# A change to a kernel

A Trainium2 kernel in raw Bass. Each change is traced through the code before it is run; then its result is given, and at the end why.

## The inputs

From the reference program:

~~~python
D_MODEL = 2048
BATCH = 1
SEQ = 256
DEPTH = 1
DEC_BATCH = 8
DEC_SEQ = 1
PAST_LEN = 2048
PAGE_SIZE = 128
N_MEM = 256
CHUNK = 128
GMLP_GROUPS = 6
GMLP_GROUP_DIM = 128
GMLP_WIDTH = GMLP_GROUPS * GMLP_GROUP_DIM
POOL_WINDOWS = (2, 4, 8, 16)
POOL_GROUPS = len(POOL_WINDOWS)
POOL_GROUP_DIM = 192
POOL_WIDTH = POOL_GROUPS * POOL_GROUP_DIM
POOL_STATE = max(POOL_WINDOWS) - 1
XA_HEADS = 4
XA_HEAD_DIM = 128
XA_WIDTH = XA_HEADS * XA_HEAD_DIM
N_BRANCHES = 3
IN_WIDTH = 2 * GMLP_WIDTH + POOL_WIDTH + XA_WIDTH + N_BRANCHES * D_MODEL
SPLITS = (GMLP_WIDTH, 2 * GMLP_WIDTH, 2 * GMLP_WIDTH + POOL_WIDTH,
          2 * GMLP_WIDTH + POOL_WIDTH + XA_WIDTH)
N_EXPERT_GROUPS = 4
EXPERTS_PER_GROUP = 8
N_EXPERTS = N_EXPERT_GROUPS * EXPERTS_PER_GROUP
TOP_K = 2
D_EXPERT = 512
EPS = 1e-6
kernel_name = "hybrid_gmlp_pool_memxattn_hmoe_step"
_drawn_inputs = setup_inputs
def setup_inputs(seed: int = 0) -> dict:
    key = jax.random.key(seed)
    ks = iter(jax.random.split(key, 48))
    f32 = jnp.float32
    def nrm(shape, scale):
        return jax.random.normal(next(ks), shape, f32) * scale
    def gain(shape):
        return 1.0 + 0.05 * jax.random.normal(next(ks), shape, f32)
    G, E = N_EXPERT_GROUPS, EXPERTS_PER_GROUP
    return {
        "x_prompt": nrm((BATCH, SEQ, D_MODEL), 1.0),
        "x_sample": nrm((DEC_BATCH, DEC_SEQ, D_MODEL), 1.0),
        "mem_prompt": nrm((BATCH, N_MEM, D_MODEL), 1.0),
        "cache_mem_k": nrm((DEPTH, DEC_BATCH, N_MEM, XA_HEADS, XA_HEAD_DIM), 1.0),
        "cache_mem_v": nrm((DEPTH, DEC_BATCH, N_MEM, XA_HEADS, XA_HEAD_DIM), 1.0),
        "state_pool": nrm((DEPTH, DEC_BATCH, POOL_STATE, POOL_WIDTH), 1.0),
        "g_mix": gain((DEPTH, D_MODEL)),
        "w_in": nrm((DEPTH, D_MODEL, IN_WIDTH), D_MODEL ** -0.5),
        "ln_v_g": gain((DEPTH, GMLP_WIDTH)),
        "ln_v_b": nrm((DEPTH, GMLP_WIDTH), 0.02),
        "w_s": nrm((DEPTH, GMLP_GROUPS, CHUNK, CHUNK), CHUNK ** -0.5),
        "b_s": gain((DEPTH, GMLP_GROUPS, CHUNK)),
        "w_pool": nrm((DEPTH, POOL_GROUPS, POOL_GROUP_DIM, POOL_GROUP_DIM), POOL_GROUP_DIM ** -0.5),
        "pool_scale": gain((DEPTH, POOL_WIDTH)),
        "g_mem": gain((DEPTH, D_MODEL)),
        "w_mkv": nrm((DEPTH, D_MODEL, 2 * XA_WIDTH), D_MODEL ** -0.5),
        "w_br_a": nrm((DEPTH, GMLP_WIDTH, D_MODEL), GMLP_WIDTH ** -0.5),
        "w_br_b": nrm((DEPTH, POOL_WIDTH, D_MODEL), POOL_WIDTH ** -0.5),
        "w_br_c": nrm((DEPTH, XA_WIDTH, D_MODEL), XA_WIDTH ** -0.5),
        "w_o": nrm((DEPTH, D_MODEL, D_MODEL), D_MODEL ** -0.5),
        "g_ffn": gain((DEPTH, D_MODEL)),
        "w_rg": nrm((DEPTH, D_MODEL, G), D_MODEL ** -0.5),
        "b_rg": nrm((DEPTH, G), 0.01),
        "w_re": nrm((DEPTH, G, D_MODEL, E), D_MODEL ** -0.5),
        "b_re": nrm((DEPTH, G, E), 0.01),
        "w_gate": nrm((DEPTH, G, E, D_MODEL, D_EXPERT), D_MODEL ** -0.5),
        "w_up": nrm((DEPTH, G, E, D_MODEL, D_EXPERT), D_MODEL ** -0.5),
        "w_down": nrm((DEPTH, G, E, D_EXPERT, D_MODEL), D_EXPERT ** -0.5),
        "g_final": gain((D_MODEL,)),
    }
def setup_inputs(seed=0):
    import zlib
    import numpy as np
    out = dict(_drawn_inputs(seed))
    spreads = {}
    factors = {'ln_v_b': 2.935, 'b_re': 8.39}
    for name, (base, spread) in spreads.items():
        noise = np.random.default_rng([zlib.crc32(name.encode()), seed]).standard_normal(out[name].shape)
        drawn = base * np.exp(spread * noise) if base else spread * noise
        out[name] = __import__('jax').numpy.asarray(drawn.astype(out[name].dtype))
    for name, factor in factors.items():
        out[name] = (out[name] * factor).astype(out[name].dtype)
    return out
~~~

## The kernel

This version passes the check below. Parts that the changes do not touch are left out, as marked.

~~~python
import concourse.bass as bass
from concourse import mybir
from contextlib import ExitStack
F32 = mybir.dt.float32
F32R = mybir.dt.float32r
BF16 = mybir.dt.bfloat16
I32 = mybir.dt.int32
ALU = mybir.AluOpType
ACT = mybir.ActivationFunctionType
AX = mybir.AxisListType
P = 128
D = 2048
# ... lines 13 to 24 left out
NG, NE = 4, 8
NX = NG * NE
# ... lines 27 to 29 left out
CAP = 32
TINY = 2.0 ** -126
EPR = 4
ROUNDS = NX // EPR
CHUNK = 4096
# ... lines 35 to 39 left out
PIECES = 2
# ... lines 41 to 63 left out
def _span(count):
    global _n
    _n += count
    return _n - count
# ... lines 68 to 86 left out
A_E = _n
# ... lines 88 to 94 left out
ACC = ((0, P, 0, P), (0, P, P, P), (S0, S0 + TS, TP - S0, S0 + TS))
# ... lines 96 to 101 left out
POOL_AT = {kk: i for i, kk in enumerate((k, kb) for k, ks in enumerate(POOL_IN) for kb in ks)}
N_PB = len(POOL_AT)
def branch_kernel(nc, io, outs):
# ... lines 105 to 108 left out
    with ctx:
        def sb(name, n, dt=F32):
            return ctx.enter_context(nc.sbuf_tensor(name, [P, n], dt))
        def sem(name):
            return ctx.enter_context(nc.semaphore(name))
# ... lines 114 to 120 left out
        npass_i = sb("npass_i", 1, I32)
        bank = [ctx.enter_context(nc.psum_tensor(f"bank{i}", [P, 512], F32)) for i in range(8)]
# ... lines 123 to 230 left out
        def weights(c, jj, e, first):
            return words(c, jj * (CHUNK // 2) + e * DE, jj * (CHUNK // 2) + (e + 1) * DE, first)
# ... lines 233 to 237 left out
        beats = view(side, at, 192).rearrange("p (t i j) -> p t i j", t=3, i=NE)
        at += 192
        duel = view(side, at, 192).rearrange("p (t i j) -> p t i j", t=3, i=NE)
        at += 192
        tie = view(side, at, NE, NE)
        at += NE * NE
# ... lines 244 to 247 left out
        sel = sel4[:, 0:96].rearrange("p (t g e) -> p t g e", t=3, g=NG)
        self_ = sel4[:, 0:96].rearrange("p (t x) -> p t x", t=3)
        at += 3 * P // 2
        lg = view(side, at, 3, 36)
        at += 108
        t32 = side[:, at:at + 96].rearrange("p (t g e) -> p t g e", t=3, g=NG)
        at += 96
        r4 = [view(side, at + 12 * i, 3, NG) for i in range(3)]
        at += 36
        r8 = [view(side, at + 24 * i, 3, NE) for i in range(6)]
# ... lines 258 to 261 left out
        r1 = [view(ring, at + 3 * i, 3) for i in range(12)]
        at += 36
        thr = view(ring, at, 9)
        at += 9
        thr2 = view(ring, at, 9)
        at += 9
        npf = view(ring, at, 2)
# ... lines 269 to 271 left out
        combx = view(side, at, 3, NX + EPR)
        comb = combx[:, :, 0:NX].rearrange("p t (g e) -> p t g e", g=NG)
        at += 108
        pos = view(side, at, 3, NX + EPR)
        at += 108
        cidx = view(side, at, CAP)
        at += CAP
# ... lines 279 to 282 left out
        Pw = side[:, at:at + 384].rearrange("p (t e c) -> p t e c", t=3, e=EPR)
# ... lines 284 to 291 left out
        xgT = view(side, 0, KT, P)
        P01 = trunk[:, CHUNK + 3 * D + KT * P:].rearrange("p (t e c) -> p t e c", t=3, e=EPR)
# ... lines 294 to 299 left out
        gains, gmixc, gmemc, gffnr = view(small, 0, 60), view(small, 0, KT), view(small, 16, KT), view(small, 32, KT)
# ... lines 301 to 319 left out
        x_in, xt_in = [sem("x0_in"), sem("x1_in")], sem("xt_in")
        first_in = [sem(f"first{i}_in") for i in range(len(FIRST_PARTS))]
        first_hi, first_lo, first_used = sem("first_hi"), sem("first_lo"), sem("first_used")
        mrow_in, mem_hi_done, mem_ready, ones_ok = sem("mrow_in"), sem("mem_hi_done"), sem("mem_ready"), sem("ones_ok")
        dg0_ready, xn_done, xn_hi_done, xn_ready, kt_ready = (
            sem("dg0_ready"), sem("xn_done"), sem("xn_hi_done"), sem("xn_ready"), sem("kt_ready"))
        gcol_in, const_in, ln_in, pool_in = sem("gcol_in"), sem("const_in"), sem("ln_in"), sem("pool_w_in")
        state_in, router_in, gfin_in = sem("state_in"), sem("router_in"), sem("gfin_in")
        cache_in = [sem(f"cache{i}_in") for i in range(6)]
        kv_out, gv_out, st_out, y_out = sem("kv_out"), sem("gv_out"), sem("st_out"), sem("y_out")
        z_ready, z_done = sem("z_ready"), sem("z_done")
        aux_ready, aux_done = sem("aux_ready"), sem("aux_done")
        br_ready, merged = sem("br_ready"), sem("merged")
        id_ok, pool_chain, rc_ok = sem("id_ok"), sem("pool_chain"), sem("rc_ok")
        act_chain, dve_chain = sem("act_chain"), sem("dve_chain")
        mem_sqrt, x_sqrt, ln_var, ln_sqrt = sem("mem_sqrt"), sem("x_sqrt"), sem("ln_var"), sem("ln_sqrt")
        ss_zero = sem("ss_zero")
        ln_done, negm_ready, exp_done = sem("ln_done"), sem("negm_ready"), sem("exp_done")
        ck_used, cv_used = sem("ck_used"), sem("cv_used")
        diff_ready, pad_ok = sem("diff_ready"), sem("pad_ok")
        s_ready, dg_ready = sem("s_ready"), sem("dg_ready")
        merge_step = sem("merge_step")
        sq_blk, sq_added, h_sqrt, sq_ready, wr_ok, sq_zero, ss_ready = (
            sem("sq_blk"), sem("sq_added"), sem("h_sqrt"), sem("sq_ready"), sem("wr_ok"), sem("sq_zero"), sem("ss_ready"))
        turned, rows_in, pos_ready = sem("turned"), sem("rows_in"), sem("pos_ready")
# ... lines 345 to 351 stand in the diff
        hi_done, lo_done, br_split, br_hi_done = sem("hi_done"), sem("lo_done"), sem("br_split"), sem("br_hi_done")
        sp_step, xcol_in = sem("sp_step"), sem("xcol_in")
        lg_exp_in, lg_exp = sem("lg_exp_in"), sem("lg_exp")
        acc_ready, x_zero = sem("acc_ready"), sem("x_zero")
        tri_ok, sel_ready, np_ready = sem("tri_ok"), sem("sel_ready"), sem("np_ready")
        e_used, p_ready, p_step, silu_done, h_ready, y_ready = (
            sem("e_used"), sem("p_ready"), sem("p_step"), sem("silu_done"), sem("h_ready"), sem("y_ready"))
        sq_done, f_var, f_sqrt, f_rms = sem("sq_done"), sem("f_var"), sem("f_sqrt"), sem("f_rms")
        cidx_step, half_full, quarter_full, spread_ok = sem("cidx_step"), sem("half_full"), sem("quarter_full"), sem("spread_ok")
        tot_ready, half_used, late_half = sem("tot_ready"), sem("half_used"), sem("late_half")
        g_ready, g_taken, half0_full = sem("g_ready"), sem("g_taken"), sem("half0_full")
        first_turned, first_taken = sem("first_turned"), sem("first_taken")
        even_turned, even_taken = sem("even_turned"), sem("even_taken")
        y_final, ya_final, fin_ready, fin_sq = (
            sem("y_final"), sem("ya_final"), sem("fin_ready"), sem("fin_sq"))
        def raw_count(n, g=0):
            return g * 64 + 16 * ((N_MKV + n) // 2 + 1)
        def lo_after(n, g=0):
            return lo_done, g * (8 * PIECES) + PIECES * (N_MKV + n + 1)
        def pair_fills(q):
            return sum(16 for k in range(q + 1) if PAIR_SLOT[k] == PAIR_SLOT[q])
        def round_fills(q):
            return sum(16 for k in range(PAIRS) if PAIR_SLOT[k] == PAIR_SLOT[q])
        units_v = dense_units.rearrange("m p n -> p m n")
        chunk_v = expert_chunks.rearrange("r c p n -> p c r n")
        pair_v = expert_chunks.rearrange("r (q t) p n -> r q (t p n)", t=2).rearrange("r q (p m) -> p q r m", p=P)
        raw = [view(ring, b * KT * P, KT, P) for b in range(2)]
        def unit_load(sp, m, b):
            sp.dma_start(raw[b].rearrange("p j c -> p (j c)").unsqueeze(1), units_v[:, m, :]).then_inc(raw_full[b], 16)
        block = ctx.enter_context(nc.Block())
        @block.sync
        def _(sp):
# ... lines 384 to 387 left out
            for i, (q, n0, n1) in enumerate(FIRST_PARTS):
# ... lines 389 to 401 left out
            row = lambda a, n: a.rearrange("(o n) -> o n", o=1).to_broadcast([n, a.shape[0]])
# ... lines 403 to 407 left out
            for n in range(6 - N_MKV, N_Z + 2):
                next_unit(N_MKV + n)
                if n in (2, 3):
# ... lines 411 to 413 left out
                    if n == 3:
                        sp.dma_start(wsT, w_s_cols).then_inc(const_in, 16)
                        sp.dma_start(bs, b_s[0].rearrange("(o g) i -> o g i", o=1).to_broadcast([P, GG, P])).then_inc(const_in, 16)
# ... lines 417 to 449 left out
                if n == 15:
                    values_load(2)
                    values_load(3)
                    sp.wait_ge(aux_ready, A_SS + 1)
# ... lines 454 to 465 left out
            def words_of(c, n0, n1, round_of, signal, first=False):
                at = place(c)[1]
                src = chunk_v[:, c, round_of, n0:n1] if c // 2 == PAIRS - 1 else pair_v[:, c // 2, round_of, at + n0:at + n1]
                sp.dma_start(words(c, n0, n1, first).rearrange("p (o n) -> p o n", o=1), src).then_inc(signal, 16)
# ... lines 470 to 494 left out
            for n in range(N_OUT - 6, N_OUT + 16):
                next_unit(N_MKV + n)
                if n == N_OUT - 6:
                    sp.wait_ge(aux_done, A_PL + 6)
                    sp.dma_start(wr, router_cols).then_inc(router_in, 16)
                    sp.dma_start(lgb[:, 0:NG], row(b_rg[0], P)).then_inc(router_in, 16)
                    sp.dma_start(lgb[:, NG:36], row(b_re[0].rearrange("g e -> (g e)"), P)).then_inc(router_in, 16)
# ... lines 502 to 512 left out
            def half_load(c, half, signal):
                words_of(c, half * (CHUNK // 2), (half + 1) * (CHUNK // 2), slice(0, 1), signal, True)
            sp.wait_ge(joint_used, 1)
# ... lines 516 to 518 left out
            sp.wait_ge(joint_used, 2)
# ... lines 520 to 523 left out
            sp.wait_ge(joint_used, 3)
# ... lines 525 to 554 left out
            sp.wait_ge(np_ready, 1)
            npass = sp.value_load(npass_i[0:1, 0:1], min_val=1, max_val=9)
            with sp.Fori(0, npass) as k:
# ... lines 558 to 581 left out
                sp.nop()
# ... lines 583 to 593 left out
        def _(pool):
# ... lines 595 to 611 left out
            pool.wait_ge(aux_ready, A_SO + 1)
            nc.gpsimd.memset(hcol[:, :, T:SLOT], 0.0).then_inc(x_zero, 1)
            pool.wait_ge(x_zero, 1)
            pool.wait_ge(gfin_in, 16)
            nc.gpsimd.tensor_copy(hcol[:, :, TP + G0], g_cols).then_inc(extra_cols, 1)
            pool.wait_ge(router_in, 48)
            nc.gpsimd.memset(side[:, 0:4 * SLOT], 0.0).then_inc(sq_zero, 1)
            nc.gpsimd.tensor_tensor(wr, wr, gffnr.unsqueeze(2).to_broadcast([P, KT, 36]), ALU.mult).then_inc(wr_ok, 1)
            pool.wait_ge(br_ready, 2 * N_GRP)
            pool.wait_ge(merged, 2 + 2 * N_GRP)
            nc.gpsimd.memset(lgT, 0.0).then_inc(lt_ok, 1)
            nc.gpsimd.tensor_tensor(fold, ident[:, 0:LG], ident[:, 64:64 + LG], ALU.add).then_inc(lt_ok, 1)
            nc.gpsimd.memset(comb, 0.0).then_inc(tri_ok, 1)
            nc.gpsimd.memset(sel4, 0.0).then_inc(tri_ok, 1)
            nc.gpsimd.iota(cidx, pattern=[[1, CAP]], base=-FAR, channel_multiplier=0,
                           allow_small_or_imprecise_dtypes=True).then_inc(tri_ok, 1)
            nc.gpsimd.iota(thr, pattern=[[CAP, 9]], base=0, channel_multiplier=0,
                           allow_small_or_imprecise_dtypes=True).then_inc(tri_ok, 1)
            nc.gpsimd.memset(ones, 1.0).then_inc(pool_chain, 1)
            nc.gpsimd.memset(tie, TINY).then_inc(pool_chain, 1)
            pool.wait_ge(pool_chain, 3)
            nc.gpsimd.affine_select(out=tri, in_=ones, compare_op=ALU.is_gt, fill=0.0, base=0,
                                    pattern=[[1, P]], channel_multiplier=-1).then_inc(pool_chain, 1)
            pool.wait_ge(pool_chain, 4)
            nc.gpsimd.affine_select(out=tri, in_=tri, compare_op=ALU.not_equal, fill=-float(FAR), base=0,
                                    pattern=[[-1, P]], channel_multiplier=1).then_inc(tri_ok, 1)
            pool.nop().then_inc(y_ready, 1)
            nc.gpsimd.affine_select(out=tie, in_=tie,
# ... lines 640 to 647 stand in the diff
                ins.then_inc(pool_chain, 1)
                pool.wait_ge(pool_chain, steps[0])
            def over(a, n):
                return a.unsqueeze(2).to_broadcast([P, 3, n])
# ... lines 652 to 657 stand in the diff
            step(G.tensor_scalar(den, dm, 1.0, None, ALU.add))
            step(G.tensor_tensor(den, den, gsum, ALU.mult))
            pool.nop().then_inc(den_ready, 1)
# ... lines 661 to 667 stand in the diff
                step(G.tensor_tensor(comb[0:p1, t0:t1], hot, esel[0:p1, t0:t1].unsqueeze(2).to_broadcast([p1, n, NG, NE]), ALU.mult))
            pool.wait_ge(p_step, 3)
            G.tensor_tensor(Pw, P01, combx[:, :, 0:EPR].unsqueeze(3).to_broadcast([P, 3, EPR, CAP]), ALU.mult).then_inc(p_ready, 1)
            G.tensor_copy(combx[:, :, NX:NX + EPR], combx[:, :, 0:EPR]).then_inc(comb_ok, 1)
        @block.scalar
        def _(act):
            act.dma_start(gains, gain_cols[:, 0:60]).then_inc(gcol_in, 16)
            chain = [0]
            def link(ins):
                chain[0] += 1
                ins.then_inc(act_chain, 1)
                act.wait_ge(act_chain, chain[0])
            def take_z(n):
                act.wait_ge(z_ready, n + 1)
                return bank[n % 2]
            def hi_piece(b, p):
                js = slice(p * KT // PIECES, (p + 1) * KT // PIECES)
                nc.scalar.activation(w_hi[b][:, js, :], raw[b][:, js, :], ACT.Copy).then_inc(hi_done, 1)
            def split_hi(b, count, used):
                act.wait_ge(raw_full[b], count)
                act.wait_ge(*used)
                for p in range(PIECES):
                    hi_piece(b, p)
            def next_hi(n):
                split_hi(n % 2, raw_count(n + 2 - N_MKV), (z_ready, n + 1))
# ... lines 693 to 697 left out
            def first_high(b, q):
                js, signal = slice(4 * q, 4 * q + 4), (first_hi, 1) if q < 3 else (hi_done, PIECES)
                nc.scalar.activation(w_hi[b][:, js, :], first_raw[b][q], ACT.Copy).then_inc(*signal)
# ... lines 701 to 769 left out
            def probs_columns(hd):
                act.wait_ge(ht_ready, hd + 1)
                if hd >= 2:
                    act.wait_ge(aux_ready, A_HO[hd - 2] + 1)
# ... lines 774 to 848 left out
            for u in range(JOINT - 2):
                split_hi(u % 2, raw_count(N_OUT + K_JOINT + u + 2), (joint_used, u + 1))
# ... lines 851 to 862 left out
            act.wait_ge(lg_exp_in, 1)
            nc.scalar.activation(r4[0], r4[0], ACT.Exp).then_inc(lg_exp, 1)
            act.wait_ge(lg_exp_in, 2)
            nc.scalar.activation(r1[5], r1[5], ACT.Exp).then_inc(lg_exp, 1)
# ... lines 867 to 872 left out
            act.wait_ge(np_ready, 1)
            npass = act.value_load(npass_i[0:1, 0:1], min_val=1, max_val=9)
            with act.Fori(0, npass) as k:
                with act.Fori(0, ROUNDS) as r:
# ... lines 877 to 879 left out
                    for n in range(4):
# ... lines 881 to 886 left out
                        for t, (p0, p1, _, _) in enumerate(ACC):
# ... lines 888 to 890 left out
                            act.wait_ge(aux_done, it * JPR + (A_E + JOB_S[n] + t + 1))
# ... lines 892 to 895 left out
            for t, (p0, p1, _, _) in enumerate(ACC):
# ... lines 897 to 907 left out
        def _(dve):
            chain = [0]
            def link(ins):
                chain[0] += 1
                ins.then_inc(dve_chain, 1)
                dve.wait_ge(dve_chain, chain[0])
            def take(job):
                dve.wait_ge(aux_ready, job + 1)
# ... lines 916 to 925 left out
            def split_lo(n, g=0, pieces=range(PIECES)):
                for p in pieces:
                    js = slice(p * KT // PIECES, (p + 1) * KT // PIECES)
                    dve.wait_ge(hi_done, g * (8 * PIECES) + (PIECES * (N_MKV + n) + p + 1))
                    V.tensor_tensor(w_lo[n % 2][:, js, :], raw[n % 2][:, js, :], w_hi[n % 2][:, js, :],
                                    ALU.subtract).then_inc(lo_done, 1)
            def mem_low(q):
                for j in range(4 * q, 4 * q + 4):
                    dve.wait_ge(mem_hi_done, j + 1)
                    V.scalar_tensor_tensor(out=mem_lo[:, j, :], in0=first_mem[q][:, j % 4, :], scalar=gmemc[:, j:j + 1],
                                           in1=mem_hi[:, j, :], op0=ALU.mult, op1=ALU.subtract).then_inc(mem_ready, 1)
            def root_diag(root, i0, i1):
                link(V.reciprocal(r_all[:, i0:i1], r_all[:, i0:i1]))
# ... lines 939 to 941 left out
            def xn_scale(q):
                ps = take(A_R)
                for j in range(4 * q, 4 * q + 4):
                    ins = V.scalar_tensor_tensor(out=xT[:, j, :], in0=xT[:, j, :], scalar=gmixc[:, j:j + 1],
                                                 in1=ps[:, 0:T], op0=ALU.mult, op1=ALU.mult)
                    if j == KT - 1:
                        ins.then_inc(aux_done, 1)
                        dve.wait_ge(aux_done, A_R + 1)
                        ins = dve.nop()
                ins.then_inc(xn_done, 1)
            def xn_low(q):
                dve.wait_ge(xn_hi_done, q + 1)
                js = slice(4 * q, 4 * q + 4)
                V.tensor_tensor(xn_lo[:, js, :], xT[:, js, :], xn_hi[:, js, :], ALU.subtract).then_inc(xn_ready, 1)
            def first_low(b, q):
                dve.wait_ge(*((first_hi, 2 * q + b + 1) if q < 3 else (hi_done, PIECES * (b + 1))))
                js, signal = slice(4 * q, 4 * q + 4), (first_lo, 1) if q < 3 else (lo_done, PIECES)
                V.tensor_tensor(w_lo[b][:, js, :], first_raw[b][q], w_hi[b][:, js, :], ALU.subtract).then_inc(*signal)
# ... lines 960 to 986 left out
            V.tensor_tensor(dg[0:TS], ident[0:TS, 0:TS].unsqueeze(1).to_broadcast([TS, GG, TS]),
                            w00[0:TS, :].unsqueeze(2).to_broadcast([TS, GG, TS]), ALU.mult).then_inc(dg_ready, 1)
# ... lines 989 to 998 left out
            V.tensor_tensor(kT, kT, ps[:, 0:NM].unsqueeze(1).to_broadcast([P, NH, NM]), ALU.mult).then_inc(aux_done, 1)
            dve.wait_ge(aux_done, A_RM + 1)
            dve.nop().then_inc(kt_ready, 1)
            split_lo(10)
            for t, (_, n) in enumerate(TILES):
# ... lines 1004 to 1010 left out
            def ln_stats(t):
# ... lines 1012 to 1014 left out
                link(V.tensor_reduce(lmu[0:n, t:t + 1], v, AX.X, ALU.add))
                link(V.tensor_scalar(lmu[0:n, t:t + 1], lmu[0:n, t:t + 1], -1.0 / BW, None, ALU.mult))
                link(V.tensor_scalar(v, v, lmu[0:n, t:t + 1], None, ALU.add))
                link(V.tensor_tensor_reduce(out=ln_sq[0:n, :], in0=v, in1=v, scale=1.0, scalar=0.0,
                                            op0=ALU.mult, op1=ALU.add, accum_out=lvar[0:n, t:t + 1]))
            def ln_apply(t):
# ... lines 1021 to 1024 left out
                ins = V.tensor_tensor(v, v, lnb[0:n, :], ALU.add)
# ... lines 1026 to 1029 left out
            def head_max(hd):
                ps = take(A_SC[hd])
                link(V.tensor_reduce(mx[:, hd, :], ps[:, :].rearrange("p (t m) -> p t m", t=2), AX.X, ALU.max))
                V.tensor_scalar(negm[:, hd, :], mx[:, hd, :], -SCALE, None, ALU.mult).then_inc(negm_ready, 1)
            def head_norm(hd):
                dve.wait_ge(exp_done, hd + 1 + (hd > 1))
                link(V.reciprocal(rs[:, hd, :], rs[:, hd, :]))
# ... lines 1037 to 1041 left out
            def sample_max():
                ps = take(A_SS)
                link(V.tensor_reduce(smx, ps[:, 0:NM], AX.X, ALU.max))
                V.tensor_scalar(snegm, smx, -SCALE, None, ALU.mult).then_inc(negm_ready, 1)
            def sample_norm():
                dve.wait_ge(exp_done, 3)
                link(V.reciprocal(srs, srs))
# ... lines 1049 to 1067 left out
            V.tensor_scalar(lvar, lvar, 1.0 / BW, EPS, ALU.mult, ALU.add).then_inc(ln_var, 1)
# ... lines 1069 to 1079 left out
            link(V.reciprocal(lvar, lvar))
# ... lines 1081 to 1087 left out
            def pool_group(g, src, other):
                w = WINDOWS[g]
                if g:
                    b0 = (1, 3, 4)[g - 1]
                    lo = w - 1
                    link(V.tensor_tensor(other[:, b0:, lo:272], src[:, b0:, lo:272], src[:, b0:, lo - w // 2:272 - w // 2],
                                         ALU.add))
# ... lines 1095 to 1097 left out
                for k, p0, p1 in pieces:
                    V.scalar_tensor_tensor(out=diff[p0:p1, k, PAD:TP], in0=src[p0:p1, k, 2 * PAD:PAD + TP], scalar=1.0 / w,
                                           in1=pT[p0:p1, k, 2 * PAD:PAD + TP], op0=ALU.mult, op1=ALU.subtract)
                    link(V.tensor_tensor(tmp16[p0:p1, :], src[p0:p1, k, PAD:2 * PAD], rc[p0:p1, g, :], ALU.mult))
                    link(V.tensor_tensor(diff[p0:p1, k, 0:PAD], tmp16[p0:p1, :], pT[p0:p1, k, PAD:2 * PAD], ALU.subtract))
                    link(V.tensor_reduce(wsum[p0:p1, :], ext[p0:p1, k, :, PAD - w:PAD], AX.X, ALU.add))
                    link(V.scalar_tensor_tensor(out=diff[p0:p1, k, TP:T], in0=wsum[p0:p1, :], scalar=1.0 / w,
                                                in1=pT[p0:p1, k, PAD + TP:PAD + T], op0=ALU.mult, op1=ALU.subtract))
# ... lines 1106 to 1114 left out
            link(V.tensor_tensor(stA[:, :, 1:272], pT[:, :, 1:272], pT[:, :, 0:271], ALU.add))
            dve.wait_ge(rc_ok, 1)
            for g, w in enumerate(WINDOWS):
                link(V.tensor_scalar(rc[:, g, :], rc[:, g, :], float(w), None, ALU.min))
            link(V.reciprocal(rc, rc))
            dve.wait_ge(ext_ready, 1)
            head_out(3)
            for t in range(2):
                for i in range(2):
                    ps, g0, n = take(A_MX + 2 * t + i), 4 * i, 4 - 2 * i
                    V.tensor_tensor(brT[:, g0:g0 + n, t * P:(t + 1) * P], ps[:, 0:n * P].rearrange("p (g i) -> p g i", g=n),
                                    bs[:, g0:g0 + n, :], ALU.add).then_inc(aux_done, 1)
            ps = take(A_MX + 4)
            V.tensor_tensor(brT[:, 0:GG, TP:T], ps[:, 0:GG * TS].rearrange("p (g t) -> p g t", g=GG),
                            bs[:, :, 0:1].to_broadcast([P, GG, TS]), ALU.add).then_inc(aux_done, 1)
# ... lines 1130 to 1143 left out
            dve.nop().then_inc(diff_ready, 1)
# ... lines 1145 to 1149 left out
            def branch_low(i):
                j0, j1 = BR_PARTS[i]
                dve.wait_ge(br_hi_done, i + 1)
                V.tensor_tensor(br_lo[:, j0:j1, :], brT[:, j0:j1, :], br_hi[:, j0:j1, :], ALU.subtract).then_inc(br_split, 1)
            def merge(g, b):
# ... lines 1155 to 1162 left out
                V.tensor_tensor(gp[:, 3, :], gp[:, 0, :], gp[:, 1, :], ALU.add).then_inc(merge_step, 1)
                dve.wait_ge(merge_step, g * 12 + (6 * b + 4))
                V.tensor_tensor(gp[:, 0, :], gp[:, 3, :], gp[:, 2, :], ALU.add).then_inc(merge_step, 1)
# ... lines 1166 to 1169 left out
                V.tensor_tensor(mg_f[:, lo_cols], gp[:, 0, :], mg_f[:, hi_cols], ALU.subtract).then_inc(merged, 1)
# ... lines 1171 to 1183 left out
            def add_residual(k):
                ps = bank[k % 2] if k < K_JOINT + 2 else bank[2 + k % 2]
                dve.wait_ge(z_ready, Z_O + k + 1)
                V.tensor_tensor(hcol[:, k, 0:T], hcol[:, k, 0:T], ps[:, 0:T], ALU.add).then_inc(z_done, 1)
            def add_squares(k):
# ... lines 1189 to 1191 left out
                V.tensor_tensor(sq_sum[:, 0:T], sq_sum[:, 0:T], sq[:, k % 2, 0:T], ALU.add).then_inc(sq_added, 1)
# ... lines 1193 to 1201 left out
            for k in range(K_JOINT + 1, KT - 1):
                add_residual(k)
                add_squares(k - 1)
            add_squares(KT - 2)
            add_residual(KT - 1)
            dve.wait_ge(z_done, Z_O + KT)
            V.tensor_tensor(sq_last[:, 0:T], hcol[:, KT - 1, 0:T], hcol[:, KT - 1, 0:T], ALU.mult).then_inc(sq_ready, 1)
            dve.wait_ge(lg_ready, KT // 2)
            dve.wait_ge(lt_ok, 1)
            V.tensor_copy(lgT[0:LG, 0:T], bank[7][0:LG, 0:T]).then_inc(lgt_ready, 1)
            dve.wait_ge(router_in, 48)
            dve.wait_ge(tri_ok, 6)
            dve.wait_ge(h_sqrt, 1)
            link(V.reciprocal(rh, rh))
            dve.wait_ge(lgs_ready, 1)
            for t in range(3):
                ins = V.scalar_tensor_tensor(out=lg[:, t, :], in0=bank[5][:, t * LG:(t + 1) * LG], scalar=rh[:, t:t + 1], in1=lgb,
                                             op0=ALU.mult, op1=ALU.add)
            link(ins)
            def over(a, n):
                return a.unsqueeze(2).to_broadcast([P, 3, n])
            def ranks(vals, n, out):
                d, ahead = (v.rearrange("p t i j -> p t (i j)")[:, :, 0:n * n].rearrange("p t (i j) -> p t i j", j=n) for v in (beats, duel))
                link(V.tensor_tensor(d, vals.unsqueeze(2).to_broadcast([P, 3, n, n]), vals.unsqueeze(3).to_broadcast([P, 3, n, n]),
                                     ALU.subtract))
# ... lines 1227 to 1233 stand in the diff
            link(V.tensor_tensor(t32, lg[:, :, NG:36].rearrange("p t (g e) -> p t g e", g=NG),
                                 ohg.unsqueeze(3).to_broadcast([P, 3, NG, NE]), ALU.mult))
            esel, oh1, oh2, rank, e2, t8 = r8
            link(V.tensor_reduce(esel, t32.rearrange("p t g e -> p t e g"), AX.X, ALU.add))
            ranks(esel, NE, rank)
            link(V.tensor_scalar(t8, rank, 2.0, None, ALU.is_lt))
            for p1, t0, t1 in ((P, 0, 2), (TS, 2, 3)):
                n = t1 - t0
                hot = ohg[0:p1, t0:t1].unsqueeze(3).to_broadcast([p1, n, NG, NE])
                V.tensor_tensor(sel[0:p1, t0:t1], hot, t8[0:p1, t0:t1].unsqueeze(2).to_broadcast([p1, n, NG, NE]),
# ... lines 1244 to 1271 stand in the diff
            dve.wait_ge(aux_done, A_E + 1)
# ... lines 1273 to 1285 stand in the diff
                with dve.Fori(0, ROUNDS) as r:
                    it = k * ROUNDS + r
                    def add(n, job):
                        for t, (p0, p1, _, _) in enumerate(ACC):
                            dve.wait_ge(aux_ready, it * JPR + (A_E + job + t + 1))
# ... lines 1291 to 1296 stand in the diff
                        dve.wait_ge(aux_ready, it * JPR + (A_E + q + 1))
                        if q == 7:
                            V.tensor_copy(slot_rms, bank[6][:, 2 * P:2 * P + 1])
                        V.tensor_scalar(xgT[:, 2 * q + 1, :], bank[6][:, 0:P], gffnr[:, 2 * q + 1:2 * q + 2], None,
                                        ALU.mult).then_inc(aux_done, 1)
                    dve.wait_ge(acc_ready, 2)
                    for t, (p0, p1, _, _) in enumerate(ACC):
                        dve.wait_ge(aux_ready, it * JPR + (A_E + JOB_LATE + t + 1))
                        V.tensor_copy(acc(t, 3 * 512, D), like(t, bank[2 + t][p0:p1, :])).then_inc(aux_done, 1)
                    dve.wait_ge(e_used, it * CPR + (CREDIT + SPARED + 1))
                    dve.wait_ge(aux_ready, it * JPR + (A_E + JOB_PW + 1))
                    V.tensor_copy(PwT, bank[7 - JOB_PW % 2][:, 0:T]).then_inc(aux_done, 1)
                    dve.wait_ge(p_ready, 1)
                    slot_hot(pos[:, :, bass.ds(r * EPR + EPR, EPR)], it + 4)
                    dve.wait_ge(comb_ok, 1)
                    slot_weights(bass.ds(r * EPR + EPR, EPR))
                    for q in range(3):
                        dve.wait_ge(g_ready, it * 4 + (q + 1))
                        V.tensor_copy(g_sb[:, q * 512:(q + 1) * 512], bank[6 + q % 2][:, :]).then_inc(g_taken, 1)
                    dve.wait_ge(silu_done, it + 1)
                    dve.wait_ge(e_used, it * CPR + (CREDIT + 16))
                    V.scalar_tensor_tensor(out=h.rearrange("s j p -> s (j p)"), in0=bank[1][:, :], scalar=slot_rms, in1=hs,
                                           op0=ALU.mult, op1=ALU.mult).then_inc(h_ready, 1)
                    dve.wait_ge(aux_ready, it * JPR + (A_E + JOB_H + 1))
                    V.tensor_copy(hT.rearrange("p j s -> p (j s)"), bank[7 - JOB_H % 2][:, :]).then_inc(aux_done, 1)
                    take_gather(0, it * JPR, JOB_NEXT)
                    dve.wait_ge(sq_done, it * 9 + 1)
                    add(0, JOB_S[0])
                    add(1, JOB_S[1])
                    add(2, JOB_S[2])
                V.tensor_scalar(cidx, cidx, float(CAP), None, ALU.add).then_inc(cidx_step, 1)
                dve.wait_ge(cidx_step, k + 1)
            dve.wait_ge(sq_done, npass * (9 * ROUNDS) + 1)
            link(V.tensor_reduce(ss_most, ssh4[:, :, 0:3], AX.X, ALU.add))
            V.tensor_scalar(ss_most, ss_most, EPS, None, ALU.add).then_inc(f_var, 1)
            for t, (p0, p1, _, _) in enumerate(ACC):
                V.tensor_tensor(acc(t, 0, 1024), acc(t, 0, 1024), like(t, g_sb[p0:p1, 0:1024]), ALU.mult)
            dve.wait_ge(g_ready, npass * (4 * ROUNDS))
            for t, (p0, p1, _, _) in enumerate(ACC):
                link(V.tensor_tensor(acc(t, 1024, 1536), acc(t, 1024, 1536), like(t, bank[0][p0:p1, :]), ALU.mult))
            def root(t):
                p0, p1, _, _ = ACC[t]
                dve.wait_ge(f_sqrt, t + 1)
                V.reciprocal(rx[p0:p1, t:t + 1], rx[p0:p1, t:t + 1]).then_inc(f_rms, 1)
# ... lines 1341 to 1343 left out
            def scale_last(t):
                p0, p1, _, _ = ACC[t]
# ... lines 1346 to 1357 left out
        def _(pe):
# ... lines 1359 to 1379 left out
            def in_parts(signal, count):
                def rows(j):
                    if j % count == 0:
                        pe.wait_ge(signal, j // count + 1)
# ... lines 1384 to 1406 left out
            def spread(base, parts, jobs=1):
# ... lines 1408 to 1410 left out
                ins.then_inc(aux_ready, jobs)
            def scores(hd):
# ... lines 1413 to 1415 left out
                ins.then_inc(aux_ready, 1)
# ... lines 1417 to 1425 left out
            def head(hd):
# ... lines 1427 to 1430 left out
                ins.then_inc(aux_ready, 1)
# ... lines 1432 to 1460 left out
            for _ in range(WARM):
# ... lines 1462 to 1473 left out
            for t, (t0, cnt) in enumerate(TILES):
                for i in range(2):
# ... lines 1476 to 1478 left out
                    ins.then_inc(aux_ready, 1)
# ... lines 1480 to 1488 left out
            sample_scores(ss, 6, TS).then_inc(aux_ready, 1)
# ... lines 1490 to 1498 left out
            ins.then_inc(aux_ready, 1)
# ... lines 1500 to 1508 left out
            sample_values(so, 6, TS).then_inc(aux_ready, 1)
# ... lines 1510 to 1515 left out
            tr(ps[:, 0:P], so_sb, ident[:, :]).then_inc(aux_ready, 1)
# ... lines 1517 to 1520 left out
            for t in range(2):
                for i in range(2):
# ... lines 1523 to 1526 left out
                    ins.then_inc(aux_ready, 1)
# ... lines 1528 to 1531 left out
            ins.then_inc(aux_ready, 1)
            for n in range(18, N_Z):
                blk(n)
            def pooled():
# ... lines 1536 to 1538 left out
                for k in (0, 3):
# ... lines 1540 to 1544 left out
                    mm(low[:, 0:T], block[0, 1][0:half], d[1][0:half], start=False, stop=True).then_inc(aux_ready, 1)
# ... lines 1546 to 1548 left out
                    mm(mid[half:P, 0:T], block[1, 2][:, half:P], d[2], start=False, stop=True).then_inc(aux_ready, 2)
# ... lines 1550 to 1552 left out
            def branches(g):
                pe.wait_ge(br_split, 3)
                for b in range(2):
                    pe.wait_ge(merged, g * 2 + (b + 1))
                    for i, (k0, k1) in enumerate(((0, 6), (6, 12), (12, 16))):
# ... lines 1558 to 1591 left out
            for u in range(JOINT):
                b, lo = u % 2, lo_after(N_OUT + K_JOINT + u)
                for i in range(JOINT):
# ... lines 1595 to 1600 left out
                    for jj in range(QUARTER):
                        j, at = QUARTER * u + jj, QUARTER * i + jj
                        if u == JOINT - 1 and i == JOINT - 1 and jj == 2:
# ... lines 1604 to 1609 left out
                    elif i == JOINT - 1:
                        ins.then_inc(joint_used, 1)
# ... lines 1612 to 1642 left out
            mm(ps[:, 0:3 * NX], tri, sel4[:, 0:3 * NX], start=True, stop=False)
            for u in range(2):
                ins = mm(ps[:, (u + 1) * NX:3 * NX].rearrange("p (t x) -> p t x", x=NX), ones,
                         self_[:, u, :].unsqueeze(1).to_broadcast([P, 2 - u, NX]), start=False, stop=u == 1)
            ins.then_inc(pos_ready, 1)
            for u in range(3):
                ins = mm(bank[4][:, 0:NX], ones, self_[:, u, :], start=u == 0, stop=u == 2)
            ins.then_inc(tot_ready, 1)
            turn(TURNED_AHEAD)
            pe.wait_ge(rows_in, 2)
            def gather(q, base, job):
                pe.wait_ge(aux_done, base + (A_E + job - 1))
                ps = bank[7 - job % 2]
                for jj in range(2):
                    for t in range(3):
                        n = (P, P, KS)[t]
                        ins = mm(ps[:, jj * P:(jj + 1) * P], xr[0:n, t, 2 * q + jj, :], P01f[0:n, t, :],
                                 start=t == 0, stop=t == 2)
                ins.then_inc(aux_ready, 1)
# ... lines 1662 to 1671 left out
            for jj, (b, signal) in enumerate(((7, first_turned), (5, aux_ready))):
                for t in range(3):
                    pe.wait_ge(p_step, t + 1)
                    n = (P, P, KS)[t]
                    ins = mm(bank[b][:, 0:P], xr[0:n, t, jj, :], P01f[0:n, t, :], start=t == 0, stop=t == 2)
                ins.then_inc(signal, 1)
            pe.wait_ge(half0_full, 48)
            pe.wait_ge(rows_in, 9)
            pe.wait_ge(first_taken, 1)
            def blocks(v):
                return v.rearrange("p (j c) -> p j c", c=P)
            def expert_round(it, first):
                def eaux(q):
                    pe.wait_ge(aux_done, it * JPR + (A_E + q - 1))
                    return bank[7 - q % 2]
                def scatter_late():
                    pe.wait_ge(y_ready, it * 4 + 1)
                    if first:
                        for t, (_, _, _, cnt) in enumerate(ACC):
                            mm(blocks(bank[2 + t][0:cnt, :]), ident[:, 0:cnt], xr[:, t, 12:16, :], start=True, stop=True).then_inc(aux_ready, 1)
                        return
                    for t, (_, _, t0, cnt) in enumerate(ACC):
                        mm(bank[2 + t][0:cnt, :], PwT[:, t0:t0 + cnt], y[:, 1, :], start=False,
                           stop=True).then_inc(aux_ready, 1)
# ... lines 1696 to 1703 left out
                def scatter(n):
                    for t, (_, _, t0, cnt) in enumerate(ACC):
# ... lines 1706 to 1708 left out
                        mm(ps[0:cnt, :], PwT[:, t0:t0 + cnt], y[:, n % 2, :], start=True, stop=True).then_inc(aux_ready, 1)
                for c in range(CPR):
# ... lines 1711 to 1714 left out
                    if 1 <= c < 8:
                        pe.wait_ge(aux_done, it * JPR + (A_E + c))
# ... lines 1717 to 1720 left out
                        ins.then_inc(aux_ready, 1)
# ... lines 1722 to 1725 left out
                    if c == 8:
                        ps = eaux(JOB_PW)
                        pe.wait_ge(p_ready, it + 1)
                        for t, (t0, cnt) in enumerate(TILES):
                            ins = tr(ps[:, t0:t0 + cnt], Pwf[0:cnt, t, :], ident[0:cnt, 0:cnt])
                        ins.then_inc(aux_ready, 1)
                    if c == 0:
                        pe.wait_ge(aux_done, it * JPR + (A_E + JOB_NEXT + 1 - JPR))
                    elif c < 8:
                        pe.wait_ge(even_taken, it * 7 + c)
                    if c == 17:
                        pe.wait_ge(p_step, it + 4)
# ... lines 1738 to 1740 left out
                    if c == 19:
                        pe.wait_ge(aux_done, it * JPR + (A_E + JOB_LATE + 3))
                        last_columns(0)
                    if c == 14:
                        pe.wait_ge(spread_ok, 2)
                        pe.wait_ge(aux_done, it * JPR + (A_E + JOB_PW + 1))
# ... lines 1747 to 1755 left out
                    if c == 16:
# ... lines 1757 to 1760 left out
                        ins.then_inc(aux_ready, 1)
                        pe.wait_ge(aux_done, it * JPR + (A_E + JOB_H + 1))
# ... lines 1763 to 1768 left out
                    for jj in range(2):
                        if jj and c == 0 and first:
                            pe.wait_ge(first_taken, 2)
                        elif jj and c < 8:
                            pe.wait_ge(aux_done, it * JPR + (A_E + c + 1))
                        if jj and c == CPR - 1:
                            last_columns(2)
                            for half, arrived in enumerate((half_full, quarter_full)):
                                pe.wait_ge(arrived, it * 16 + 16)
                                part = words(c, (2 + half) * (CHUNK // 4), (3 + half) * (CHUNK // 4), first)
                                part = part.rearrange("p (e n) -> p e n", e=EPR)
                                for e in range(EPR):
                                    sl = slice(e * CAP, (e + 1) * CAP)
# ... lines 1782 to 1784 left out
                        for e in range(EPR):
                            sl = slice(e * CAP, (e + 1) * CAP)
                            if c < 16:
                                j = 2 * (c % 8) + jj
                                ins = mm(bank[c // 8][sl, :], xgT[:, j, sl], weights(c, jj, e, first), start=j == 0, stop=j == KT - 1)
                            else:
                                n, j = (c - 16) // 2, 2 * (c % 2) + jj
                                ins = mm(bank[2 + n][sl, :], hT[:, j, sl], weights(c, jj, e, first),
                                         start=j == 0, stop=j == 3)
                        if first and jj == 0 and c < HALVED:
# ... lines 1795 to 1797 left out
            pe.wait_ge(np_ready, 1)
            npass = pe.value_load(npass_i[0:1, 0:1], min_val=1, max_val=9)
# ... lines 1800 to 1802 left out
            for t, (_, _, t0, cnt) in enumerate(ACC):
# ... lines 1804 to 1808 left out
def pack_experts(w_gate, w_up, w_down):
    import numpy as np
    out = np.empty((ROUNDS, CPR, P, CHUNK), np.float32)
    into = out.reshape(ROUNDS, CPR, P, 2, EPR, DE)
    for i, w in enumerate((w_gate, w_up)):
        w = np.asarray(w).reshape(ROUNDS, EPR, KT // 2, 2, P, DE)
        into[:, 8 * i:8 * i + 8] = w.transpose(0, 2, 4, 3, 1, 5)
    w = np.asarray(w_down).reshape(ROUNDS, EPR, 2, 2, P, 4, 512)
    into[:, 16:].reshape(ROUNDS, 4, 2, P, 2, EPR, 512)[:] = w.transpose(0, 5, 2, 4, 3, 1, 6)
    ends = out[:, CPR - 1, :, CHUNK // 2:]
    halves = ends.reshape(ROUNDS, P, EPR, 2, 256).transpose(0, 1, 3, 2, 4)
    out[:, CPR - 1, :, CHUNK // 2:] = np.ascontiguousarray(halves).reshape(ROUNDS, P, CHUNK // 2)
    for q in range(PAIRS - 1):
        order = slice(None, None, -1) if HIGH_FIRST[PAIR_SLOT[q]] else slice(None)
        both = out[:, 2 * q:2 * q + 2][:, order].transpose(0, 2, 1, 3)
# ... lines 1824 to 1866 left out
def pool_blocks(w_pool):
# ... lines 1868 to 1871 left out
    blocks = [full[kb * P:(kb + 1) * P, k * P:(k + 1) * P] for k, ks in enumerate(POOL_IN) for kb in ks]
# ... lines 1873 to 1880 left out
def router_columns(w_rg, w_re):
    import numpy as np
    both = np.concatenate([np.asarray(w_rg)[0], np.asarray(w_re)[0].transpose(1, 0, 2).reshape(D, NX)], axis=1)
    return np.ascontiguousarray(both.reshape(KT, P, NG + NX).transpose(1, 0, 2))
def kernel(**inputs):
# ... lines 1886 to 1905 left out
    for i, shape in enumerate(_OUTS):
# ... lines 1907 to 1909 left out
    res = [_np.asarray(r.results[0][f"out_{i}"]).reshape(shape) for i, shape in enumerate(_OUTS)]
# ... lines 1911 to 1914 left out
~~~

## The check

Each version is built for the chip and then run in the instruction-level simulator with its race detector on. The run must end, and the outputs must be finite and agree with the reference within bounds. A version can fail by a data race, a semaphore race, a deadlock, NaN or inf, wrong values, a read of memory that it has not written, or a refusal by the build. The simulator fills memory that was never written with NaN and refuses most reads of bytes that still belong to an earlier tile.

## Change 1, to the kernel above

~~~diff
--- before.py
+++ after.py
@@ -345,7 +345,8 @@
         extra_cols = sem("extra_cols")
         lt_ok, lgt_ready, lgs_ready = sem("lt_ok"), sem("lgt_ready"), sem("lgs_ready")
         lg_ready, ht_ready, ht_done = sem("lg_ready"), sem("ht_ready"), sem("ht_done")
-        joint_used, comb_ok, den_ready, den_inverse = sem("joint_used"), sem("comb_ok"), sem("den_ready"), sem("den_inverse")
+        joint_used, comb_ok, den_ready, den_inverse, oh_ready = (
+            sem("joint_used"), sem("comb_ok"), sem("den_ready"), sem("den_inverse"), sem("oh_ready"))
         pads_ok, qp_ready, u_used, ext_ready = sem("pads_ok"), sem("qp_ready"), sem("u_used"), sem("ext_ready")
         wsT_ok, zero_ok = sem("wsT_ok"), sem("zero_ok")
         raw_full = [sem("raw0_full"), sem("raw1_full")]
@@ -640,8 +641,9 @@
                                     compare_op=ALU.is_ge, fill=0.0, base=0, pattern=[[-1, NE], [1, NE]],
                                     channel_multiplier=0).then_inc(tri_ok, 1)
             G = nc.gpsimd
-            gexp, ohg, gsum, dm, den = r4[0], r4[1], r1[2], r1[5], r1[6]
-            esel, oh1, oh2, _, e2, _ = r8
+            gexp, ohg, halves, gmax, gsum, m1, m2, dm, den, inverse = r4[0], r4[1], r4[2], r1[0], r1[2], r1[3], r1[4], r1[5], r1[6], r1[7]
+            esel, oh1, oh2, two, e2, four = r8
+            gl = lg[:, :, 0:NG]
             steps = [4]
             def step(ins):
                 steps[0] += 1
@@ -652,6 +654,19 @@
             for i, (k0, k1) in enumerate(((0, K_JOINT), (K_JOINT, KT))):
                 pool.wait_ge(z_done, Z_O + k1)
                 G.tensor_copy(hcol[:, k0:k1, TP + S0:TP + S0 + TS], hcol[:, k0:k1, TP:T]).then_inc(extra_cols, 1)
+            pool.wait_ge(oh_ready, 1)
+            step(G.tensor_tensor(halves, ohg, gl, ALU.mult))
+            step(G.tensor_tensor(two[:, :, 0:2], halves[:, :, 0:2], halves[:, :, 2:4], ALU.add))
+            step(G.tensor_tensor(gmax, two[:, :, 0], two[:, :, 1], ALU.add))
+            step(G.tensor_tensor(gexp, gl, over(gmax, NG), ALU.subtract))
+            pool.nop().then_inc(lg_exp_in, 1)
+            for oh, m in ((oh1, m1), (oh2, m2)):
+                step(G.tensor_tensor(e2, oh, esel, ALU.mult))
+                step(G.tensor_tensor(four[:, :, 0:4], e2[:, :, 0:4], e2[:, :, 4:8], ALU.add))
+                step(G.tensor_tensor(two[:, :, 0:2], four[:, :, 0:2], four[:, :, 2:4], ALU.add))
+                step(G.tensor_tensor(m, two[:, :, 0], two[:, :, 1], ALU.add))
+            step(G.tensor_tensor(dm, m2, m1, ALU.subtract))
+            pool.nop().then_inc(lg_exp_in, 1)
             pool.wait_ge(lg_exp, 2)
             step(G.tensor_tensor(r4[2][:, :, 0:2], gexp[:, :, 0:2], gexp[:, :, 2:4], ALU.add))
             step(G.tensor_tensor(gsum, r4[2][:, :, 0], r4[2][:, :, 1], ALU.add))
@@ -661,7 +676,7 @@
             step(G.tensor_tensor(e2, oh2, over(dm, NE), ALU.mult))
             step(G.tensor_tensor(esel, oh1, e2, ALU.add))
             pool.wait_ge(den_inverse, 1)
-            step(G.tensor_tensor(esel, esel, over(den, NE), ALU.mult))
+            step(G.tensor_tensor(esel, esel, over(inverse, NE), ALU.mult))
             for p1, t0, t1 in ((P, 0, 2), (TS, 2, 3)):
                 n = t1 - t0
                 hot = ohg[0:p1, t0:t1].unsqueeze(3).to_broadcast([p1, n, NG, NE])
@@ -1227,7 +1242,7 @@
                 link(V.tensor_tensor(ahead, d, tie[:, 0:n, 0:n].unsqueeze(1).to_broadcast([P, 3, n, n]), ALU.is_ge))
                 link(V.tensor_reduce(out, ahead, AX.X, ALU.add))
             gl = lg[:, :, 0:NG]
-            gmax, km, gsum, m1, m2, dm, den, w1, w2 = r1[0], r1[1], r1[2], r1[3], r1[4], r1[5], r1[6], r1[7], r1[8]
+            den, inverse = r1[6], r1[7]
             ohg = r4[1]
             ranks(gl, NG, r4[2])
             link(V.tensor_scalar(ohg, r4[2], 1.0, None, ALU.is_lt))
@@ -1244,28 +1259,14 @@
                                 ALU.mult).then_inc(sel_ready, 1)
             dve.wait_ge(sel_ready, 2)
             link(V.tensor_scalar(oh1, rank, 1.0, None, ALU.is_lt))
-            link(V.tensor_tensor(oh2, t8, oh1, ALU.subtract))
+            V.tensor_tensor(oh2, t8, oh1, ALU.subtract).then_inc(oh_ready, 1)
             dve.wait_ge(pos_ready, 1)
             ps_pos = bank[6][:, 0:96].rearrange("p (t x) -> p t x", t=3)
             for t in range(3):
                 V.tensor_tensor(P01[:, t], ps_pos[:, t, 0:EPR].unsqueeze(2).to_broadcast([P, EPR, CAP]),
                                 cidx.unsqueeze(1).to_broadcast([P, EPR, CAP]), ALU.is_equal).then_inc(p_step, 1)
-            link(V.tensor_reduce(gmax, gl, AX.X, ALU.max))
-            V.tensor_tensor(r4[0], gl, over(gmax, NG), ALU.subtract).then_inc(lg_exp_in, 1)
-            for jj, (b, signal, count) in enumerate(((7, first_turned, 1), (5, aux_ready, A_E + 1))):
-                dve.wait_ge(signal, count)
-                V.tensor_scalar(xgT[:, jj, :], bank[b][:, 0:P], gffnr[:, jj:jj + 1], None, ALU.mult).then_inc(first_taken, 1)
-            link(V.tensor_tensor(e2, oh1, esel, ALU.mult))
-            link(V.tensor_reduce(m1, e2, AX.X, ALU.add))
-            link(V.tensor_tensor(e2, oh2, esel, ALU.mult))
-            def slot_hot(places, count):
-                V.tensor_tensor(P01, places.unsqueeze(3).to_broadcast([P, 3, EPR, CAP]),
-                                cidx.unsqueeze(1).unsqueeze(1).to_broadcast([P, 3, EPR, CAP]), ALU.is_equal).then_inc(p_step, 1)
-                dve.wait_ge(p_step, count)
-            def slot_weights(e0):
-                V.tensor_tensor(Pw, P01, combx[:, :, e0].unsqueeze(3).to_broadcast([P, 3, EPR, CAP]), ALU.mult).then_inc(p_ready, 1)
-            link(V.tensor_reduce(m2, e2, AX.X, ALU.add))
-            V.tensor_tensor(dm, m2, m1, ALU.subtract).then_inc(lg_exp_in, 1)
+            dve.wait_ge(first_turned, 1)
+            V.tensor_scalar(xgT[:, 0, :], bank[7][:, 0:P], gffnr[:, 0:1], None, ALU.mult).then_inc(first_taken, 1)
             link(V.tensor_copy(pos[:, :, 0:NX], ps_pos))
             dve.wait_ge(tot_ready, 1)
             V.tensor_reduce(npf[:, 0:1], bank[4][:, 0:NX], AX.X, ALU.max).then_inc(aux_done, 1)
@@ -1273,13 +1274,19 @@
             link(V.tensor_scalar(thr2, thr, npf[:, 0:1], None, ALU.is_lt))
             link(V.tensor_reduce(npf[:, 1:2], thr2, AX.X, ALU.add))
             V.tensor_copy(npass_i[:, :], npf[:, 1:2]).then_inc(np_ready, 1)
+            dve.wait_ge(aux_ready, A_E + 1)
+            V.tensor_scalar(xgT[:, 1, :], bank[5][:, 0:P], gffnr[:, 1:2], None, ALU.mult).then_inc(first_taken, 1)
+            def slot_hot(places, count):
+                V.tensor_tensor(P01, places.unsqueeze(3).to_broadcast([P, 3, EPR, CAP]),
+                                cidx.unsqueeze(1).unsqueeze(1).to_broadcast([P, 3, EPR, CAP]), ALU.is_equal).then_inc(p_step, 1)
+                dve.wait_ge(p_step, count)
+            def slot_weights(e0):
+                V.tensor_tensor(Pw, P01, combx[:, :, e0].unsqueeze(3).to_broadcast([P, 3, EPR, CAP]), ALU.mult).then_inc(p_ready, 1)
             def take_gather(q, base, job):
                 dve.wait_ge(aux_ready, base + (A_E + job + 1))
                 V.tensor_tensor(xgT[:, 2 * q:2 * q + 2, :], bank[7 - job % 2][:, 0:2 * P].rearrange("p (j t) -> p j t", j=2),
                                 gffnr[:, 2 * q:2 * q + 2].unsqueeze(2).to_broadcast([P, 2, P]), ALU.mult).then_inc(aux_done, 1)
             link(V.tensor_scalar(pos[:, :, NX:NX + EPR], pos[:, :, 0:EPR], -float(CAP), None, ALU.add))
-            dve.wait_ge(den_ready, 1)
-            V.reciprocal(den, den).then_inc(den_inverse, 1)
             dve.wait_ge(np_ready, 1)
             npass = dve.value_load(npass_i[0:1, 0:1], min_val=1, max_val=9)
             with dve.Fori(0, npass) as k:
@@ -1291,6 +1298,9 @@
                             xv = acc(t, n * 512, (n + 1) * 512)
                             V.tensor_tensor(xv, xv, like(t, bank[7 - (job + t) % 2][p0:p1, :]), ALU.add).then_inc(aux_done, 1)
                     for q in range(1, 8):
+                        if q == 4:
+                            dve.wait_ge(den_ready, 1)
+                            V.reciprocal(inverse, den).then_inc(den_inverse, 1)
                         dve.wait_ge(even_turned, it * 7 + q)
                         V.tensor_scalar(xgT[:, 2 * q, :], bank[7][:, 0:P], gffnr[:, 2 * q:2 * q + 1], None,
                                         ALU.mult).then_inc(even_taken, 1)
~~~

### Trace

1. Inventory, in the diff's order.
 - New semaphore `oh_ready`.
 - Pool aliases: `halves`=r4[2], `gmax`=r1[0], `m1`/`m2`=r1[3]/r1[4], `inverse`=r1[7], `two`=r8[3], `four`=r8[5], and `gl` over `lg`.
 - Pool gains the max, the selected logits and `dm`, with two `lg_exp_in` increments.
 - The Pool product that scales `esel` reads `inverse` instead of `den`.
 - DVE names shrink to `den, inverse`. The `oh2` write increments `oh_ready` instead of being linked.
 - DVE loses the max, `m1`, `m2` and `dm` work. The bank 7 scale stays, and the bank 5 scale moves behind `np_ready`'s producer.
 - `slot_hot` and `slot_weights` move.
 - The reciprocal leaves the code before the loop and enters `for q in range(1, 8)` at `q == 4`, inside both `Fori` loops, writing `inverse`.

2. Do the Pool inputs exist at `oh_ready`? `lg`, `ohg`, `esel` and `oh1` were each written under `link`, so they completed before `oh2` issued. `oh2` carries the increment itself. `t8` is read by the selection ops, which `sel_ready` 2 covers, and by `oh2`. `rank` has its last read in the linked `oh1`. Overwriting r8[5] and r8[3] as `four` and `two` is therefore ordered. `over` is defined before the new lines.

3. Are the Pool sums right? For four groups, `halves` holds one nonzero. `two[:, :, 0:2]` adds 0,1 to 2,3, and `gmax` adds the pair, giving the selected maximum. For eight experts the chain is 8 to 4 to 2 to 1, twice, and `dm = m2 - m1`. The shapes are [P,3,4], [P,3,2] and [P,3]. All operands are SBUF, which suits GpSimd. The Trainium skill's GPSIMD page says a Pool instruction is not a barrier between cores; each `step` also waits on `pool_chain`, and the counts start at 4 and rise by one.

4. Exponentials: the first nop increments `lg_exp_in` after the step for `gexp` has completed, and ACT runs Exp on r4[0]. The second follows `dm` in r1[5]. Pool waits for `lg_exp` 2 before summing. Order is kept, and each wait has one producer.

5. PSUM moves. Bank 7 is still read before `first_taken` 1. Bank 6 is copied to `pos` under `link`, then bank 4 is reduced with `aux_done`. Bank 5 is now read after that, yielding `first_taken` 2. PE waits for 2 at `jj` 1, `c` 0. PE's wait for gather `c` 1 is on `aux_done` A_E+1, which still follows the reads of banks 6 and 7. The second early gather waits on `p_step` and not on `first_taken`, so no cycle forms.

6. Can the moved reciprocal deadlock? At q=1,2,3 DVE needs only PE's turned blocks. At q=4 it waits for `den_ready`, which needs Pool and ACT but not the loop. Pool then gets `den_inverse` 1 and later signals `p_ready`. PE asks for `p_ready` at `c == 8`, after q=7. The chain is acyclic.

7. Does `xgT` overwrite Pool's scratch earlier than before? `xgT` starts at side word 0; q=1..3 write words 256 to 1023, and q=4 starts at 1024. The base of `lg` is on an omitted line. The wait at q=4 orders every write from word 1024 upward behind Pool's `gl` reads. Before the change, DVE entered the loop while Pool could still read `esel` and `ohg`, so those regions already had to lie outside the loop's unordered writes. Nothing printed places `lg` below word 1024; no fault is shown.

8. What does the reciprocal do on each trip? Round 0: `den_inverse` becomes 1. Round 1: `den_ready` is still at least 1, so DVE again executes `V.reciprocal(inverse, den)`, giving 2. Round 7 gives 8; with nine passes the count reaches 72. Pool's only wait is for 1, and it comes from round 0. Is round 1's write ordered with Pool's read of `inverse`? DVE waits for `p_ready` 1 in round 0, and Pool gives it only after all weight steps. That access closes.

9. Who owns those bytes in round 1? `r1 = [view(ring, at + 3 * i, 3) for i in range(12)]` puts `den` in r1[6] and `inverse` in r1[7], in `ring`. The same tensor takes streamed weights: `raw` is a view of `ring`. Some of SP's expert loads go through `words`, whose body and slot bases are omitted, and `at` for r1 is omitted too. The other ring scratch (`thr`, `thr2`, `npf`) dies before the loop; `combx`, `pos` and `cidx`, which must survive rounds, are in `side`, and `npass_i` has its own tensor. The old code wrote `den` once before the loop, and Pool's last read of it preceded `p_ready` 1, which PE awaits at `c == 8`. Loads released by later `e_used` credits may reuse the bytes after that point.

10. If a weight slot covers r1, the trip in round 1 reads r1[6] and writes three words of r1[7] on each partition while SP's DMA or PE's weight reads use them. The wait on `den_ready` is already met and orders nothing with a DMA. `even_turned` concerns the gather and PE's work before it, not a load still in flight. The printed lines contain no wait protecting such a slot from DVE. Whether the slot covers r1 is not printed; the split between scratch in `ring` and persistent data in `side` makes it plausible, not proven.

11. Weighing. The arithmetic, the Pool chain, the bank order and the semaphore counts all close. The riskiest new access is the repeated write of `inverse` in `ring` from round 1 on. If the ring is refilled there, the first failure would be an unordered access between DVE and a weight load or its PE reader, ahead of any wrong value. If r1 lies in a part never refilled, the repeat is harmless. The forecast leans slightly to the race, with real doubt.

Verdict before the run: it fails with a data race (chance of passing: 47 in 100).

### Result

The version passed the check.

## Why change 1 passed

A near version failed with a data race:

~~~text
PsumBankConflict: PSUM bank conflict (core 0): PE WRITE(bank6) and the earlier DVE READ(bank6) both use PSUM bank 6, partitions 0-31, and nothing orders them: the earlier instruction is DVE instruction #583 and engine PE is only synchronized with DVE instructions through #582.
Prior Instruction I-2384 : DVE TensorCopy out=[dt.float32@side_set+12396:[[21520, 128], [36, 3], [1, 32]]] in=[dt.float32@bank6_set:[[512, 128], [1, 96]]]  update:S[dve_chain]++1
[cut]
~~~

From that version to this one:

~~~diff
--- before.py
+++ after.py
@@ -1266,4 +1266,7 @@
                 V.tensor_tensor(P01[:, t], ps_pos[:, t, 0:EPR].unsqueeze(2).to_broadcast([P, EPR, CAP]),
                                 cidx.unsqueeze(1).to_broadcast([P, EPR, CAP]), ALU.is_equal).then_inc(p_step, 1)
+            dve.wait_ge(first_turned, 1)
+            V.tensor_scalar(xgT[:, 0, :], bank[7][:, 0:P], gffnr[:, 0:1], None, ALU.mult).then_inc(first_taken, 1)
+            link(V.tensor_copy(pos[:, :, 0:NX], ps_pos))
             dve.wait_ge(tot_ready, 1)
             V.tensor_reduce(npf[:, 0:1], bank[4][:, 0:NX], AX.X, ALU.max).then_inc(aux_done, 1)
@@ -1272,7 +1275,6 @@
             link(V.tensor_reduce(npf[:, 1:2], thr2, AX.X, ALU.add))
             V.tensor_copy(npass_i[:, :], npf[:, 1:2]).then_inc(np_ready, 1)
-            for jj, (b, signal, count) in enumerate(((7, first_turned, 1), (5, aux_ready, A_E + 1))):
-                dve.wait_ge(signal, count)
-                V.tensor_scalar(xgT[:, jj, :], bank[b][:, 0:P], gffnr[:, jj:jj + 1], None, ALU.mult).then_inc(first_taken, 1)
+            dve.wait_ge(aux_ready, A_E + 1)
+            V.tensor_scalar(xgT[:, 1, :], bank[5][:, 0:P], gffnr[:, 1:2], None, ALU.mult).then_inc(first_taken, 1)
             def slot_hot(places, count):
                 V.tensor_tensor(P01, places.unsqueeze(3).to_broadcast([P, 3, EPR, CAP]),
@@ -1281,5 +1283,4 @@
             def slot_weights(e0):
                 V.tensor_tensor(Pw, P01, combx[:, :, e0].unsqueeze(3).to_broadcast([P, 3, EPR, CAP]), ALU.mult).then_inc(p_ready, 1)
-            link(V.tensor_copy(pos[:, :, 0:NX], ps_pos))
             def take_gather(q, base, job):
                 dve.wait_ge(aux_ready, base + (A_E + job + 1))
~~~

The easiest place to break is PSUM bank 6. Its last read by DVE in the setup is `link(V.tensor_copy(pos[:, :, 0:NX], ps_pos))`, and PE later writes gathers into that bank. In the passing version the copy is linked and stands before `V.tensor_reduce(npf[:, 0:1], bank[4][:, 0:NX], AX.X, ALU.max).then_inc(aux_done, 1)`. It also precedes the second `first_taken`. PE's `pe.wait_ge(aux_done, it * JPR + (A_E + c))`, and its wait for `first_taken` 2, therefore both imply that the copy has finished.

The near version put the copy after the reduce and after both scales. The message names the pair: DVE TensorCopy #583 reading bank 6 and a later PE write, with PE synchronized only through #582. That instruction is likely the second scale, whose increment satisfies `pe.wait_ge(first_taken, 2)`. Neither signal covered the copy. The rule comes from the message, and the Trainium skill's PSUM page agrees: accesses by two engines to one bank and quadrant must be ordered.

Moving the bank 5 scale later is safe, because PE still waits for its `first_taken`. The reciprocal at `q == 4` repeats every round, but Pool's reads of `inverse` precede `p_ready`, which DVE awaits in round 0. The passing run reported no conflict on the repeated writes.

On a chip. No chip run of this version is shown, and a pass in the simulator leaves that open.

The trace in hindsight. Step 11 went wrong. Step 10 asked whether a streamed weight slot covers r1 and found no printed access that does, and step 11 still turned this into the forecast of a data race. The forecast race in `ring` needs two accesses to the same bytes, and only `V.reciprocal(inverse, den)` was named.

Steps 9 and 10 supplied the weight by inference: `thr`, `thr2` and `npf` being finished before the loop, and `combx` lying in `side`, do not show that r1's words are refilled. The printed code fixes r1 only as `view(ring, at + 3 * i, 3)`, so the suspicion should have stayed a doubt and not the leading finding.

Step 7 says that `esel` and `ohg` already had to avoid the loop's writes. That does not extend to `lg`, which Pool now reads while DVE may be at q=1 to 3. The step admits this and closes it only by the absence of a shown fault. Step 5 reached the correct bank 6 order, but did not name it in step 11 as the place most exposed. The counts in step 8 (1, 2, 8 and 72) are right.

To carry over. When consumer work on DVE is reordered around signals that PE waits for, check that the last DVE read of each PSUM bank stands before the signal that lets PE rewrite that bank. Call a data race only when both accesses can be named.
